# A change to a kernel

A Trainium2 kernel in Tile. Each change is traced through the code before it is run; then its result is given, and at the end why.

## The inputs

From the reference program:

~~~python
D_MODEL = 1024
BATCH = 1
SEQ = 1024
DEPTH = 2
GRID_W = 64
CTX_LEN = 256
HEAD = 64
D_RWKV = D_MODEL // 2
H_RWKV = D_RWKV // HEAD
D_CONV = D_MODEL // 4
D_FOUR = D_MODEL - D_RWKV - D_CONV
FOUR_GROUP = 64
G_FOUR = D_FOUR // FOUR_GROUP
LORA_W = 64
LORA_A = 64
LORA_G = 128
D_RWKV_IN = 3 * D_RWKV + 2 * LORA_W + 2 * LORA_A + LORA_G
RWKV_SPLITS = (D_RWKV, 2 * D_RWKV, 3 * D_RWKV, 3 * D_RWKV + LORA_W, 3 * D_RWKV + 2 * LORA_W,
               3 * D_RWKV + 2 * LORA_W + LORA_A, 3 * D_RWKV + 2 * LORA_W + 2 * LORA_A)
D_IN = D_RWKV_IN + 3 * D_CONV + D_FOUR
CONV_W = 3
N_GROUPS = 4
EXPERTS_PER_GROUP = 8
N_EXPERTS = N_GROUPS * EXPERTS_PER_GROUP
TOP_K = 2
D_EXPERT = D_MODEL // 2
MOE_BLOCK = 128
RMS_EPS = 1e-6
GN_EPS = 64e-5
kernel_name = "hybrid_rwkv7_shortconv_fourier_hmoe_dit"
_drawn_inputs = setup_inputs
def setup_inputs(seed: int = 0) -> dict:
    key = jax.random.key(seed)
    k = jax.random.split(key, 32)
    f32 = jnp.float32
    L, D = DEPTH, D_MODEL
    def nrm(i, shape, s):
        return jax.random.normal(k[i], shape, f32) * s
    return {
        "x": nrm(0, (BATCH, SEQ, D), 1.0),
        "c": nrm(1, (BATCH, D), 1.0),
        "ctx": nrm(2, (BATCH, CTX_LEN, D), 1.0),
        "c_ctx": nrm(3, (D,), 1.0),
        "ada_w": nrm(4, (L, D, 6 * D), 0.5 * D ** -0.5),
        "ada_b": nrm(5, (L, 6 * D), 0.02),
        "norm1_g": 1.0 + nrm(6, (L, D), 0.05),
        "norm2_g": 1.0 + nrm(7, (L, D), 0.05),
        "w_in": nrm(8, (L, D, D_IN), D ** -0.5),
        "mu_shift": jax.random.uniform(k[9], (L, D_RWKV_IN), f32),
        "decay_w0": jax.random.uniform(k[10], (L, 2, D_RWKV), f32, -6.0, -1.0),
        "decay_w2": nrm(11, (L, 2, LORA_W, D_RWKV), 0.5 * LORA_W ** -0.5),
        "iclr_a0": nrm(12, (L, 2, D_RWKV), 0.1),
        "iclr_a2": nrm(13, (L, 2, LORA_A, D_RWKV), 0.5 * LORA_A ** -0.5),
        "gate_g2": nrm(14, (L, LORA_G, D_RWKV), LORA_G ** -0.5),
        "k_k": 0.85 + nrm(15, (L, D_RWKV), 0.05),
        "k_a": 1.0 + nrm(16, (L, D_RWKV), 0.05),
        "r_k": nrm(17, (L, H_RWKV, HEAD), 0.1),
        "gn_w": 1.0 + nrm(18, (L, D_RWKV), 0.05),
        "gn_b": nrm(19, (L, D_RWKV), 0.02),
        "conv_w": nrm(20, (L, CONV_W, D_CONV), 0.5),
        "conv_gain": 1.0 + nrm(21, (L, D_CONV), 0.05),
        "four_gain": 1.0 + nrm(22, (L, D_FOUR), 0.05),
        "w_out": nrm(23, (L, D, D), D ** -0.5),
        "router_g_w": nrm(24, (L, D, N_GROUPS), D ** -0.5),
        "router_g_b": nrm(25, (L, N_GROUPS), 0.01),
        "router_e_w": nrm(26, (L, D, N_EXPERTS), D ** -0.5),
        "router_e_b": nrm(27, (L, N_EXPERTS), 0.01),
        "exp_gate": nrm(28, (L, N_EXPERTS, D, D_EXPERT), D ** -0.5),
        "exp_up": nrm(29, (L, N_EXPERTS, D, D_EXPERT), D ** -0.5),
        "exp_down": nrm(30, (L, N_EXPERTS, D_EXPERT, D), D_EXPERT ** -0.5),
        "final_g": 1.0 + nrm(31, (D,), 0.05),
    }
def setup_inputs(seed=0):
    import zlib
    import numpy as np
    out = dict(_drawn_inputs(seed))
    spreads = {}
    factors = {'decay_w2': 4.782,
     'iclr_a0': 5.141,
     'k_a': 2.698,
     'gn_w': 4.719,
     'gn_b': 7.865,
     'conv_gain': 3.537,
     'four_gain': 3.595,
     'router_g_b': 20.278,
     'router_e_b': 21.201,
     'norm2_g': 2.686}
    for name, (base, spread) in spreads.items():
        noise = np.random.default_rng([zlib.crc32(name.encode()), seed]).standard_normal(out[name].shape)
        drawn = base * np.exp(spread * noise) if base else spread * noise
        out[name] = __import__('jax').numpy.asarray(drawn.astype(out[name].dtype))
    for name, factor in factors.items():
        out[name] = (out[name] * factor).astype(out[name].dtype)
    return out
~~~

## The kernel

This version passes the check below. Parts that the changes do not touch are left out, as marked.

~~~python
import math
import numpy as np
from contextlib import contextmanager, nullcontext
import concourse.bass as bass
import concourse.tile as tile
import concourse.bacc as bacc
from concourse import mybir
F32 = mybir.dt.float32
F32R = mybir.dt.float32r
I32 = mybir.dt.int32
U32 = mybir.dt.uint32
AF = mybir.ActivationFunctionType
OP = mybir.AluOpType
AX = mybir.AxisListType
PSUM = bass.MemoryType.PSUM
DRAM = bass.MemoryType.DRAM
P = 128
D = 1024
L = 1024
LC = 256
T = L + LC
NT = T // P
# ... lines 23 to 28 left out
C = 64
NCH = T // C
# ... lines 31 to 42 left out
HT, HC = T // 2, NCH // 2
# ... lines 44 to 47 left out
for _n, _w in (("g1", 8), ("mu", 15), ("w0", 8), ("a0", 8), ("kk", 4), ("ka", 4), ("rk", 4), ("gnw", 4),
# ... lines 49 to 52 left out
class Pace:
    def __init__(self, tc):
        self.tc, self.points, self.left, self.later, self.last = tc, [], 0.0, [], None
        self.open = False
    HOLD = 1e9
    def go(self):
        if self.cost == self.HOLD:
            self.left = 0.0
# ... lines 61 to 64 left out
    def point(self, mm, weight):
        self.points.append((mm.ins, weight))
# ... lines 67 to 80 left out
    def feed(self, n):
        points, self.points = self.points, []
        total = sum(w for _, w in points)
        for ins, w in points:
            self.left += w * n / total
            first = True
            while self.cost is not None and self.left > self.cost / 2:
                self.left -= self.cost
# ... lines 89 to 94 left out
class K:
    def __init__(self, tc, a):
        self.tc, self.nc, self.a = tc, tc.nc, a
    def vec(self, n, i=0, w=None):
        o, ww = VOFF[n]
        return self.vt[:, o + i:o + i + (w or 1)]
# ... lines 101 to 105 left out
        return self.sp.tile(shape, dt, name="hl", bufs=NH)
# ... lines 107 to 122 left out
        before = {}
# ... lines 124 to 130 left out
    def split(self, hi, lo, src, eng=None):
        nc = self.nc
        nc.scalar.activation(hi, src, AF.Copy)
        (eng or nc.vector).tensor_tensor(lo, src, hi.bitcast(F32), op=OP.subtract)
    def consts(self, pool):
        nc, a = self.nc, self.a
        self.ident = pool.tile([P, P], F32, name="ident")
        nc.sync.dma_start(self.ident, a["ident"])
# ... lines 139 to 166 left out
    def ada(self, cols, wt, bt, ps, dst=None):
        nc, a = self.nc, self.a
        st = {}
        part = [slice(32 * q, 32 * q + 2) for q in range(2 * len(cols))]
        half = [(l, slice(c0 + q * 512, c0 + (q + 1) * 512)) for l, c0 in cols for q in range(2)]
        def loads(k):
            ws = []
            for l, c0 in cols:
                ws.append(wt())
                nc.sync.dma_start(ws[-1], a["ada_w"][l, k * P:(k + 1) * P, c0:c0 + 1024])
            if k == KD - 1:
                st["b"] = bt()
                for p, (l, cs) in zip(part, half):
                    nc.sync.dma_start(st["b"][p, :], a["ada_b"][l, cs][None, :].to_broadcast([2, 512]))
            return ws
        def work(k, ws):
            if k == 0:
                st["ps"] = ps()
            for q, p in enumerate(part):
                nc.tensor.matmul(st["ps"][p, :], self.cc[:, k, :], ws[q // 2][:, q % 2 * 512:q % 2 * 512 + 512],
                                 start=(k == 0), stop=(k == KD - 1))
# ... lines 188 to 190 left out
            for q, (p, (l, cs)) in enumerate(zip(part, half)):
                nc.vector.tensor_tensor(b[p, :], st["ps"][p, :], b[p, :], op=OP.add)
                if dst is None:
# ... lines 194 to 196 left out
                for j in range(4):
                    nc.tensor.matmul(pt[:, 2 * j:2 * j + 2], b[p, j * P:(j + 1) * P], self.ident[p, p], start=True,
                                     stop=True)
                nc.vector.tensor_copy(dst[:, 4 * q:4 * q + 4].rearrange("p q s -> p (q s)"), pt[:, :8])
        return [(lambda k=k: loads(k), lambda ws, k=k: work(k, ws)) for k in range(KD)]
    def norm_tile(self, xt, sp, n=D):
# ... lines 203 to 207 left out
        nc.scalar.activation(sd, ss, AF.Sqrt, bias=self.eps[:, 0:1], scale=1.0 / n)
        r = sp.tile([P, 1], F32, name="nrm_r")
        nc.vector.reciprocal(r, sd)
        return r
    def begin(self, l):
        tc, nc = self.tc, self.nc
        self.hp = tc.alloc_tile_pool(name="hp", bufs=1, reuse_waits="tile")
        self.hh = self.hp.tile([P, KD, T], F32R, name="hh")
        self.hl_ = self.hp.tile([P, KD, T], F32R, name="hl")
        self.n1 = tc.alloc_tile_pool(name="n1", bufs=2, reuse_waits="tile")
        self.n1p = tc.alloc_tile_pool(name="n1p", bufs=2, space=PSUM, reuse_waits="tile")
        self.am = self.n1.tile([P, 8, 2], F32, name="am", bufs=1)
        self.vt = self.vts[l]
        self.pre = {}
    def begun(self):
        self.n1p.release()
        self.n1.release()
    def weights(self, l, j):
        hp = self.hp
        wr = hp.tile([P, KD, P], F32, name="wr")
        self.nc.sync.dma_start(wr, self.a["w_in"][l, j])
        wh = hp.tile([P, KD, P], F32R, name="wh", bufs=2)
        wl = hp.tile([P, KD, P], F32R, name="wl", bufs=2)
        self.split(wh, wl, wr)
        return wh, wl
    def scales(self):
        nc = self.nc
        nc.vector.scalar_tensor_tensor(self.am, self.mc[:, 8:16], 1.0,
                                       self.vec("g1", 0, 8)[:, :, None].to_broadcast([P, 8, 2]),
                                       op0=OP.add, op1=OP.mult)
    def norm1(self, t0, xs):
        nc = self.nc
        n, w = len(xs), 1 if t0 < 2 else 0
        for k in range(KD):
            ps = self.n1p.tile([P, 512], F32, name="n1ps", bufs=4)
            for i, xn in enumerate(xs):
                nc.tensor.transpose(ps[:, i * P:(i + 1) * P], xn[:, k * P:(k + 1) * P], self.ident)
            hf = self.n1.tile([P, 512], F32, name="hf", bufs=3)
            if k % 2:
                nc.scalar.activation(hf[:, :n * P], ps[:, :n * P], AF.Identity, bias=self.mc[:, k, w:w + 1],
                                     scale=self.am[:, k, w:w + 1])
            else:
                nc.vector.tensor_scalar(hf[:, :n * P], ps[:, :n * P], self.am[:, k, w:w + 1],
                                        self.mc[:, k, w:w + 1], op0=OP.mult, op1=OP.add)
            sl = slice(t0 * P, (t0 + n) * P)
            self.split(self.hh[:, k, sl], self.hl_[:, k, sl], hf[:, :n * P], nc.gpsimd if k % 4 == 3 else None)
    def start(self, x):
        nc, tc = self.nc, self.tc
        self.begin(0)
        wp = tc.alloc_tile_pool(name="ad", bufs=2, side="right", reuse_waits="tile")
        pp = tc.alloc_tile_pool(name="adp", bufs=1, space=PSUM, reuse_waits="tile")
        w_a = lambda: wp.tile([P, 1024], F32, name="w", bufs=10)
        p_a = lambda: pp.tile([P, 512], F32, name="ps", bufs=2)
        b_a = lambda: wp.tile([P, 512], F32, name="b", bufs=2)
        mc = self.ada([(0, 0), (0, D)], w_a, b_a, p_a, self.mc)
        xs = []
        for t in range(NT):
            xt = wp.tile([P, D], F32, name="xt", bufs=NT)
            nc.sync.dma_start(xt, x[t * P:(t + 1) * P, :])
            r = self.norm_tile(xt, wp)
            nc.vector.tensor_scalar(xt, xt, r, None, op0=OP.mult)
            xs.append(xt)
            if t == 1:
                for loads, work in mc:
                    work(loads())
                self.scales()
        for j in (12, 13):
            self.pre[j] = self.weights(0, j)
        for t0, n in ((0, 2), (2, 4), (6, 4)):
            self.norm1(t0, xs[t0:t0 + n])
        for p in (pp, wp):
            p.release()
        self.begun()
    def inproj(self, l, last):
        nc, tc, a = self.nc, self.tc, self.a
        t0_, ns = (2, 1) if last else (0, 2)
        tl = slice(t0_ * P, T)
        hh, hl = self.hh, self.hl_
        sp = tc.alloc_tile_pool(name="ip", bufs=1, reuse_waits="tile")
        un = tc.alloc_tile_pool(name="un", bufs=1, side="right", reuse_waits="tile")
        pp = tc.alloc_tile_pool(name="ipp", bufs=1, space=PSUM, reuse_waits="tile")
        qp = tc.alloc_tile_pool(name="ipq", bufs=1, space=PSUM, reuse_waits="tile")
        up = tc.alloc_tile_pool(name="unp", bufs=1, space=PSUM, side="right", reuse_waits="tile")
# ... lines 291 to 298 stand in the diff
        rst = un.tile([P, HT], F32, name="rst")
        nc.vector.memset(rst, 1.0)
        nc.vector.memset(rst.rearrange("q (u t) -> q u t", t=C)[:, :, 0:1], 0.0)
        msk = un.tile([P, 2, 2, P], F32, name="msk")
        nc.sync.dma_start(msk, a["amask"])
        w2 = un.tile([P, 512], F32, name="w2")
        a2 = un.tile([P, 512], F32, name="a2")
        nc.sync.dma_start(w2, a["decay_w2"][l])
        nc.sync.dma_start(a2, a["iclr_a2"][l])
        zs = sp.tile([P, T], F32, name="zs")
        nc.gpsimd.memset(zs, 0.0)
        bk_ = [up, 2]
        def bank():
            return bk_[0].tile([P, 1024], F32, name="ps1", bufs=bk_[1])
        def project(j, use, ctx=True):
            wh, wl = self.pre.pop(j) if j in self.pre else self.weights(l, j)
            for c0, n in NCK if ctx else NCK[1:]:
                ps = None
                for k in range(KD):
                    for i, (w, h) in enumerate(((wh, hh), (wh, hl), (wl, hh))):
                        with (yield n / 512):
                            if ps is None:
                                ps = pp.tile([P, 512], F32, name="pb", bufs=2)
                                pace.open = True
                            mm = nc.tensor.matmul(ps[:, :n], w[:, k, :], h[:, k, c0:c0 + n], start=(k == 0 and i == 0),
                                                  stop=(k == KD - 1 and i == 2))
                        pace.last = mm.ins
                use(ps[:, :n], slice(c0, c0 + n))
                pace.open = False
                between()
        tags = ["X", "X", "gt", "zt", "ar", "bk"]
        def w_a():
            tags.append(tags.pop(0))
            return un.tile([P, D], F32, name=tags[-1], bufs=2 if tags[-1] == "X" else 1)
        adas, loaded = [], []
        for c0 in (2 * D, 4 * D):
            adas += self.ada([(l, c0), (l, c0 + D)], w_a, lambda: un.tile([P, 512], F32, name="kd", bufs=2),
                             lambda: qp.tile([P, 512], F32, name="pq"))
        def between():
            while adas and len(loaded) < 3:
                loads, work = adas.pop(0)
                loaded.append((work, loads()))
            if loaded:
                work, ws = loaded.pop(0)
                work(ws)
        def evac(new):
            dst = []
            def use(ps, sl):
                if not dst:
                    dst.append(new())
                nc.scalar.activation(dst[0][:, sl], ps, AF.Copy)
            return dst, use
        def times(dst):
            return lambda ps, sl: nc.vector.tensor_tensor(dst[:, sl], dst[:, sl], ps, op=OP.mult)
        def shifted(j, name, bufs=1, ctx=True):
            dst, use = evac(lambda: (un if name == "la" else sp).tile([P, T], F32, name=name, bufs=bufs))
            yield from project(j, use, ctx)
            z = dst[0]
            zl = z[:, LC:].rearrange("p (r c) -> p r c", c=64)
            sl = zs[:, LC:].rearrange("p (r c) -> p r c", c=64)
            nc.sync.dma_start(sl[0:P:4, :, 1:], zl[0:P:4, :, :-1])
            nc.sync.dma_start(sl[1:P:4, :, :-1], zl[1:P:4, :, 1:])
            nc.sync.dma_start(zs[2:P:4, LC + 64:], z[2:P:4, LC:T - 64])
            nc.sync.dma_start(zs[3:P:4, LC:T - 64], z[3:P:4, LC + 64:])
            if ctx:
                nc.sync.dma_start(zs[0:P:2, 1:LC], z[0:P:2, :LC - 1])
                nc.sync.dma_start(zs[1:P:2, :LC - 1], z[1:P:2, 1:LC])
            else:
                nc.gpsimd.memset(z[:, :LC], 0.0)
            ts = slice(0, T) if ctx else slice(LC, T)
            nc.scalar.activation(z[:, ts], z[:, ts], AF.Copy, scale=om[:, j:j + 1])
            nc.vector.scalar_tensor_tensor(z[:, ts], zs[:, ts], self.vec("mu", j), z[:, ts], op0=OP.mult, op1=OP.add)
            return z
        def norms(p, k):
            sq = sp.tile([P, T], F32, name="v")
            nc.scalar.activation(sq, k, AF.Square, scale=self.vec("kk", p))
            def late():
                ps = qp.tile([P, 512], F32, name="pl")
                for t in range(NT):
                    with pace.after() if t == 0 else nullcontext():
                        nc.tensor.matmul(ps[:, 2 * t:2 * t + 2], sq[:, t * P:(t + 1) * P], self.hsel2, start=True,
                                         stop=True)
                inv = sp.tile([P, NT, 2], F32, name="inv", bufs=2)
                invf = inv.rearrange("q t e -> q (t e)")
                nc.scalar.activation(invf, ps[:, :2 * NT], AF.Sqrt)
                nc.vector.tensor_scalar(invf, invf, 1e-12, None, op0=OP.max)
                nc.vector.reciprocal(invf, invf)
# ... lines 386 to 397 stand in the diff
        cv = lambda t, hf: t[:, hf * HT:(hf + 1) * HT].rearrange("q (c t) -> q c t", t=C)
        flat = lambda v: v.rearrange("q c t -> q (c t)")
        def gates(p, hf, d, lw, la):
            t0 = hf * HT
            hs = slice(64 * d, 64 * d + 64)
            sg = un.tile([P, HC, C], F32, name="sg")
            aa = un.tile([P, HC, C], F32, name="aa")
            for i, (w, src, dst) in enumerate(((w2, lw, sg), (a2, la, aa))):
                ps = bank().rearrange("q (h t) -> q h t", h=2)[:, :, :320]
                for q in range(2):
                    mm = nc.tensor.matmul(ps[:, q], w[hs, p * P:(p + 1) * P],
                                          src[hs, t0 + 320 * q:t0 + 320 * (q + 1)], start=True, stop=True)
# ... lines 410 to 416 stand in the diff
            Ei = un.tile([P, HC, C], F32, name="Ei")
            nc.scalar.activation(E, sg, AF.Exp, scale=-CC)
            nc.scalar.activation(Ei, sg, AF.Exp, scale=CC)
            return aa, E, Ei
        def factors(p, hf, d, r, k, kk, g, kds):
            aa, E, Ei = g
            rev = slice(None, None, -1) if d else slice(None)
# ... lines 424 to 440 stand in the diff
            else:
                nc.vector.tensor_tensor(ar[:, 0, :, 1:], kk[:, :, C - 2::-1], E[:, :, :0:-1], op=OP.mult)
# ... lines 443 to 455 stand in the diff
                ps = bank().rearrange("q (e c s t) -> q e c s t", e=2, s=2, t=C)
# ... lines 457 to 463 stand in the diff
                    mv = msk[:, d, e].rearrange("q (s t) -> q s t", s=2)
                    nc.vector.tensor_tensor(Xs[e][:, :, c0:c0 + n].rearrange("q s c t -> q c s t"), ps[:, e, :n],
                                            mv[:, None].to_broadcast([P, n, 2, C]), op=OP.mult)
            for e in range(2):
                h, o = half(e), half(1 - e)
                X = Xs[e]
                sn = "q s (n c) t -> q (s n) (c t)"
                for v, rows in ((ar[h], h), (X[o], o)):
                    nc.sync.dma_start(self.rlD[d][e][img, rows, p, :].rearrange("m q x -> q m x"),
                                      v.rearrange(sn, c=2))
                nc.sync.dma_start(self.abD[d][hf * 5:hf * 5 + 5, h, 1, p, :].rearrange("n q x -> q n x"),
                                  X[h, 1].rearrange("q (n c) t -> q n (c t)", c=2))
                m = (2 * place[p, hf, d] + e) * HC
                nc.sync.dma_start(self.mats(self.gD, m, HC), X[h, 0])
# ... lines 478 to 485 stand in the diff
                ch = slice(hf * HC + c0, hf * HC + c0 + n)
                nc.sync.dma_start(self.btD[d][ch, :, p, :].rearrange("c q x -> q c x"), bt[:, :n])
        def inverse(u0, n, eng, new=None):
            j0, n = u0 * 4 * HC, n * 4 * HC
            if new is None:
                gt, tmp = (un.tile([P, w], F32, name=name)[:n] for w, name in ((1024, "gt"), (256, "tmp")))
            else:
                gt = new()[:n]
                gt, tmp = gt[:, :1024], gt[:, 1024:1280]
            gt = gt.rearrange("q (i a) -> q i a", a=32)
            nc.sync.dma_start(gt, self.diag(self.gD, j0, n))
            nc.gpsimd.memset(gt.rearrange("q s t -> q (s t)")[:, 0:1024:33], 1.0)
            for j in range(30, 0, -1):
                w = 31 - j
                tv = tmp[:, :j * w].rearrange("q (i a) -> q i a", a=w)
                eng.tensor_tensor(tv, gt[:, 0:j, j:j + 1].to_broadcast([n, j, w]),
                                  gt[:, j:j + 1, j + 1:32].to_broadcast([n, j, w]), op=OP.mult)
                eng.tensor_tensor(gt[:, 0:j, j + 1:32], gt[:, 0:j, j + 1:32], tv, op=OP.add)
            def finish():
                if new is None:
                    xt = un.tile([P, 32, 32], F32, name="zt")[:n]
                    nc.scalar.activation(xt, gt.rearrange("q i a -> q a i"), AF.Copy)
                    nc.sync.dma_start(self.diag(self.gD, j0, n), gt)
                else:
                    xs = [qp.tile([P, 512], F32, name=name)[:n].rearrange("q (a i) -> q a i", i=32)
                          for name in ("pq", "pl")]
                    for x, sl in zip(xs, (slice(0, 16), slice(16, 32))):
                        nc.scalar.activation(x, gt[:, :, sl].rearrange("q i a -> q a i"), AF.Copy)
                    nc.sync.dma_start(self.diag(self.gD, j0, n), gt)
                    xt = gt
                    for x, sl in zip(xs, (slice(0, 16), slice(16, 32))):
                        nc.scalar.activation(xt[:, sl], x, AF.Copy)
                nc.sync.dma_start(self.diag(self.xD, j0, n), xt)
            return finish
        def merge(u, new, bank="pq"):
            p, hf, d = places[u]
            mt = new()
            AM = mt[:, :HC * C].rearrange("q (u t) -> q u t", t=C)
            XP = mt[:, HC * C:HC * C + HC * 32].rearrange("q (u t) -> q u t", t=32)
            ro = [(slice(64 * e, 64 * e + 32), slice(64 * e + 32, 64 * e + 64)) for e in range(2)]
            lo, hi = slice(0, 32), slice(32, 64)
            for e, (r, o) in enumerate(ro):
                m = (2 * u + e) * HC
                nc.sync.dma_start(AM[64 * e:64 * e + 64], self.mats(self.gD, m, HC))
                nc.sync.dma_start(XP[r], self.mats(self.xD, m, HC)[lo, :, lo])
            def work(ctx):
                for st in range(2):
                    pq = qp.tile([P, 512], F32, name=bank)[:, :HC * 32].rearrange("q (u t) -> q u t", t=32)
                    for c in range(HC):
                        for r, o in ro:
                            with ctx:
                                if st == 0:
                                    mm = nc.tensor.matmul(pq[o, c, :], AM[r, c, hi], XP[r, c, :], start=True, stop=True)
                                else:
                                    mm = nc.tensor.matmul(pq[r, c, :], XP[o, c, :], AM[o, c, hi], start=True, stop=True)
                            ctx = nullcontext()
                    pace.point(mm, W_MERGE)
                    for e, (r, o) in enumerate(ro):
                        if st == 0:
                            nc.scalar.activation(XP[o], pq[o], AF.Copy)
                        else:
                            nc.scalar.activation(AM[r, :, hi], pq[r], AF.Copy)
                nc.sync.dma_start(self.abD[d][hf * 5:hf * 5 + 5, :, 0, p, :].rearrange("n q x -> q n x"),
                                  AM.rearrange("q (n c) t -> q n (c t)", c=2))
            return work
        def values(p):
            zo = yield from shifted(8 + p, "v")
            nc.sync.dma_start(self.vT[p], zo)
            def late():
                for t0 in range(0, NT, 4):
                    n = min(4, NT - t0)
                    ps = qp.tile([P, 512], F32, name="pl").rearrange("q (t e d) -> q t e d", e=2, d=C)
                    for t in range(n):
                        with pace.after() if t == 0 else nullcontext():
                            nc.tensor.transpose(ps[:, t].rearrange("q e d -> q (e d)"),
                                                zo[:, (t0 + t) * P:(t0 + t + 1) * P], self.ident)
                    vt = un.tile([P, 4, 2, C], F32, name="bt", bufs=2)
                    nc.scalar.activation(vt[:, :n], ps[:, :n], AF.Copy)
                    for e in range(2):
                        nc.sync.dma_start(self.vE[e][t0 * P:(t0 + n) * P, p * C:(p + 1) * C].rearrange(
                            "(t q) d -> q t d", q=P), vt[:, :n, e, :])
            pace.defer(Q_LATE, late)
        def conv(i):
            dst, use = evac(lambda: sp.tile([P, T], F32, name="r", bufs=2))
            yield from project(17 + i, use, not last)
            z = dst[0]
            yield from project(19 + i, times(z), not last)
            y = sp.tile([P, T], F32, name="k", bufs=2)
            nc.vector.tensor_scalar(y[:, tl], z[:, tl], self.vec("cw", 2 + i), None, op0=OP.mult)
            for s0, n in SEG[1:] if last else SEG:
                nc.vector.scalar_tensor_tensor(y[:, s0 + 1:s0 + n], z[:, s0:s0 + n - 1], self.vec("cw", i),
                                               y[:, s0 + 1:s0 + n], op0=OP.mult, op1=OP.add)
                nc.vector.scalar_tensor_tensor(y[:, s0:s0 + n - 1], z[:, s0 + 1:s0 + n], self.vec("cw", 4 + i),
# ... lines 579 to 587 left out
        def conv_norm(ys):
            ys, sq = zip(*ys)
            yield from pause(Q_NORM[0])
            ps = bank()
# ... lines 592 to 595 left out
            inv = sp.tile([P, NT, 2], F32, name="inv", bufs=2).rearrange("q t e -> q (t e)")[:, t0_:NT]
            nc.scalar.activation(inv, ps[:, t0_:NT], AF.Sqrt, bias=self.eps[:, 0:1], scale=1.0 / 256)
            nc.vector.reciprocal(inv, inv)
            yield from pause(Q_NORM[1])
            for c0 in range(t0_, NT, 5):
                n = min(5, NT - c0)
                ps = bank()
                for t in range(n):
                    nc.tensor.matmul(ps[:, t * P:(t + 1) * P], inv[:, c0 - t0_ + t:c0 - t0_ + t + 1].to_broadcast([P, P]),
                                     self.ident, start=True, stop=True)
                sl = slice(c0 * P, (c0 + n) * P)
                for i in range(2):
                    nc.vector.scalar_tensor_tensor(ys[i][:, sl], ys[i][:, sl], self.vec("cg", i), ps[:, :n * P],
# ... lines 609 to 611 left out
        def spill(i):
            dst, use = evac(lambda: sp.tile([P, T], F32, name="v"))
            yield from project(21 + i, use, not last)
            nc.sync.dma_start(self.fD[i][:, tl], dst[0][:, tl])
        def fourier(i):
# ... lines 617 to 631 left out
            for t0 in range(0, nt, 4):
                ps = bank()
# ... lines 634 to 638 left out
                nc.scalar.activation(xc[:, t0:t0 + n].rearrange("q t s c -> q (t s c)"), ps[:, :256 * n], AF.Copy)
            nc.sync.dma_start(self.xcD[:, :nt, :, i * P:(i + 1) * P].rearrange("q t s c -> q (t s) c"),
                              xc[:, :nt].rearrange("q t s c -> q (t s) c"))
            ps = bank()
# ... lines 643 to 645 left out
            nc.scalar.activation(xe[:, :ns].rearrange("q s c -> q (s c)"), ps[0:1, :P * ns], AF.Copy)
# ... lines 647 to 679 left out
        units = [(p, hf, d) for p in range(2) for hf in range(2) for d in range(2)]
# ... lines 681 to 687 left out
        zt = lambda: un.tile([P, 1024], F32, name="zt")
        x2 = lambda: un.tile([P, 1024], F32, name="X", bufs=2)
        by_l = lambda: sp.tile([P, T], F32, name="lw")
        prev, merging = None, None
        for u, (p, hf, d) in enumerate(units):
# ... lines 693 to 696 left out
            g = gates(p, hf, d, *lw)
            if prev is not None:
                attn(*prev)
            if u % 2 == 0:
                kk, kds = heads(p, hf, rks[p][1], invs[p]), []
            prev = (p, hf, d) + factors(p, hf, d, *rks[p], kk, g, kds)
# ... lines 703 to 713 left out
        mg = [merge(9 + i, new, ("pq", "pl")[i % 2]) for i, new in enumerate((x2, x2, lambda: un.tile([P, 1024], F32, name="bk")))]
# ... lines 715 to 721 left out
        un.release()
# ... lines 723 to 743 left out
    def fourier2(self, last, sp, pp):
# ... lines 745 to 759 left out
        def finish(ps_u, v, m, n=2):
            d = sp.tile([P, 2, 256], F32, name="fd", bufs=2)
            if v is None:
                nc.scalar.activation(d[:m, :n].rearrange("q s c -> q (s c)"), ps_u, AF.Copy)
            else:
                nc.scalar.activation(d[:m, 1], ps_u, AF.Copy)
# ... lines 766 to 772 left out
            nc.scalar.activation(r[:m, :n], ss[:m, :n], AF.Sqrt, bias=self.eps[:m, 0:1], scale=1.0 / 256)
            nc.vector.reciprocal(r[:m, :n], r[:m, :n])
            for i in range(n):
                nc.scalar.activation(d[:m, i], d[:m, i], AF.Copy, scale=r[:m, i:i + 1])
            return d
        def middle(_):
# ... lines 779 to 791 left out
            for i in range(2):
                nc.vector.tensor_scalar(mid[:, :ns, i], ps[:, :ns, i], self.vec("fg", i), None, op0=OP.mult)
# ... lines 794 to 799 left out
        def rows(s, lt, dt):
# ... lines 801 to 815 left out
            for q in range(2):
                for i in range(2):
                    nc.tensor.transpose(pt[:, q, i], d[:, q, i * P:(i + 1) * P], self.ident)
            last = lt == n - 1
            lo = 1 if lt == 0 else 0
            w = P - lo
            fz = self.ld([P, 2, 2, P + 1], F32)
            for i in range(2):
                nc.vector.tensor_scalar(fz[:, 0, i, :P], pt[:, 0, i], self.vec("fg", i), None, op0=OP.mult)
                rv = pt[:, 1, i, P - 1:0:-1] if lo else pt[:, 1, i, ::-1]
                nc.vector.tensor_scalar(fz[:, 1, i, 1:1 + w], rv, self.vec("fg", i), None, op0=OP.mult)
# ... lines 827 to 856 left out
    def scan(self, l, last):
        nc, a = self.nc, self.a
        sp, pp = self.sc, self.scp
# ... lines 860 to 865 left out
        def half(e):
            return slice(64 * e, 64 * e + 64)
        def load(d, n):
# ... lines 869 to 871 left out
            for e in range(2):
                RL = ld([P, 2, 4, 2, C], F32)
# ... lines 874 to 877 left out
            AB = ld([P, 2, 4, 2, C], F32)
            nc.sync.dma_start(AB.rearrange("q s p c t -> q (s p c t)"), self.abD[d][hg].rearrange("q s p x -> q (s p x)"))
            ABs[d, n] = AB
            BT = ld([P, 2, 4, 2, C], F32)
# ... lines 882 to 887 left out
        def values(d, n):
            VS = self.st([P, 2, 2, 4, C], F32)
            VSs[d, n] = VS
            t0 = 2 * seq[d][n] * C
            for e in range(2):
                nc.sync.dma_start(VS[half(1 - e), :, e].rearrange("q c p d -> q c (p d)"),
                                  self.vE[e][t0:t0 + 2 * C, :].rearrange("(c q) d -> q c d", q=C))
        def step(d, n, i):
            RL, BT, AB = RLs[d, n], BTs[d, n], ABs[d, n]
# ... lines 897 to 899 left out
            VS = VSs[d, n]
            RS = pp.tile([P, 2, 4, C], F32, name="pR", bufs=2)
            YU = pp.tile([P, 2, 4, C], F32, name="pU", bufs=2)
            for p in range(4):
                for e in range(2):
                    mm = nc.tensor.matmul(RS[half(e), 0, p, :], RL[e][:, 0, p, c, :], VS[:, c, e, p, :],
                                          start=(p == 0), stop=True, skip_group_check=True)
            if read:
                for p in range(4):
                    for e in range(2):
                        mm = nc.tensor.matmul(YU[half(e), 0, p, :], RL[e][:, 1, p, c, :], VS[:, c, e, p, :],
                                              start=(p == 0), stop=False, skip_group_check=True)
            self.pace.point(mm, W_SCAN[0])
            RH = sp.tile([P, 4, C], F32, name="RH", bufs=2)
            nc.scalar.activation(RH, RS[:, 0], AF.Copy)
            for p in range(4):
                for e in range(2):
                    h = half(e)
                    mm = nc.tensor.matmul(YU[h, 1, p, :], AB[h, 0, p, c, :], RH[h, p, :],
                                          start=(p == 0 and not read), stop=True, skip_group_check=True)
            self.pace.point(mm, W_SCAN[1])
            for e in range(2):
                nc.scalar.activation(VS[half(e), c, e], YU[half(e), 1], AF.Copy, scale=-1.0)
            nxt = (n, order(d)[1]) if i == 0 else (n + 1, order(d)[0]) if n < 9 else None
            if nxt is not None:
                for p in range(4):
                    for e in range(2):
                        mm = nc.tensor.matmul(RS[half(e), 1, p, :], BT[:, c, p, e, :], VS[:, c, e, p, :],
                                              start=False, stop=True, skip_group_check=True)
                self.pace.point(mm, W_SCAN[2])
# ... lines 930 to 932 left out
                nc.vector.tensor_tensor(ST[d], tm, self.wc[d][:, :, ch:ch + 1].to_broadcast([P, 4, C]), op=OP.mult)
                nc.vector.tensor_copy(VN[half(0), nxt[1], 0], ST[d][half(0)])
                nc.scalar.activation(VN[half(1), nxt[1], 1], ST[d][half(1)], AF.Copy)
            if read:
                for p in range(4):
                    for e in range(2):
                        h = half(e)
# ... lines 940 to 942 left out
                nc.scalar.activation(yt, YU[:, 0], AF.Copy)
# ... lines 944 to 946 left out
        for d in range(2):
            for e in range(2):
                nc.gpsimd.memset(VSs[d, 0][half(e), order(d)[0], e], 0.0)
# ... lines 950 to 964 left out
    def reader(self, l):
        nc, a = self.nc, self.a
        sp, pp = self.sp, self.scp
# ... lines 968 to 971 left out
        for h in range(2):
            for p in range(4):
                hs = slice(64 * h, 64 * h + 64)
                nc.vector.tensor_scalar(blk[hs, p, hs], self.ones[hs, 0:64], self.vec("rk", p)[hs], None, op0=OP.mult)
        def readout(t, early=False):
            tk = slice(t * P, (t + 1) * P)
            pool, name = (self.pp, "pA") if early else (self.scp, "pR")
            bank = lambda: pool.tile([P, 4, P], F32, name=name, bufs=2)
            bufs = [self.ld([P, 2, 512], F32) for _ in range(2)]
            y, yb = (bufs[0][:, d].rearrange("q (e p d) -> q e p d", e=2, p=4) for d in range(2))
            for d, dst in ((0, y), (1, yb)):
                nc.sync.dma_start(dst.rearrange("q e p d -> q e (p d)"), self.yD[d][:, tk].rearrange("e q x -> q e x"))
# ... lines 984 to 996 left out
            nc.gpsimd.tensor_tensor(y, y, mean[:, :, None].to_broadcast([P, 8, C]), op=OP.subtract)
# ... lines 998 to 1000 left out
            nc.scalar.activation(var, var, AF.Sqrt, bias=self.eps[:, 1:2], scale=1.0 / C)
            nc.vector.reciprocal(var, var)
            yn = bufs[0][:, 1].rearrange("q (p e d) -> q p e d", p=4, e=2)
            for e in range(2):
                nc.vector.tensor_tensor(yn[:, :, e, :], y[:, 4 * e:4 * e + 4, :],
                                        var[:, 4 * e:4 * e + 4, None].to_broadcast([P, 4, C]), op=OP.mult)
            ps = bank()
# ... lines 1008 to 1012 left out
            ps = bank()
            for p in range(4):
                nc.tensor.transpose(ps[:, p, :], bufs[0][:, 1, p * P:(p + 1) * P], self.ident)
            for p in range(4):
                nc.scalar.activation(o[:, p, :], ps[:, p, :], AF.Identity, bias=self.vec("gnb", p),
                                     scale=self.vec("gnw", p))
            nc.vector.tensor_tensor(o, o, vv, op=OP.add)
            ps = bank()
# ... lines 1021 to 1037 left out
    def outproj(self, l, last, xin, xmid, hx, readout, ots, route):
        nc, a = self.nc, self.a
        sp, pp = self.sp, self.pp
        def row(src):
            return src[None, :].to_broadcast([P, D])
# ... lines 1043 to 1046 left out
        nc.sync.dma_start(rb, a["router_b"][l][None, :].to_broadcast([P, 36]))
# ... lines 1048 to 1062 left out
        def transposed(src, k4, hT):
            pt = self.scp.tile([P, 4, P], F32, name="pU", bufs=2)
            for k in range(4):
                kk = k4 * 4 + k
                nc.tensor.transpose(pt[:, k, :], src[:, kk * P:(kk + 1) * P], self.ident)
            nc.scalar.activation(hT[:, k4 * 4:k4 * 4 + 4], pt, AF.Copy)
# ... lines 1069 to 1079 left out
        def project(t, ot, md, i, pair, near, at):
            tk = slice(t * P, (t + 1) * P)
# ... lines 1082 to 1087 left out
            for n in range(2):
                fs = slice(n * 512, (n + 1) * 512)
# ... lines 1090 to 1105 left out
            nc.scalar.activation(r, ss, AF.Sqrt, bias=self.eps[:, 0:1], scale=1.0 / D)
# ... lines 1107 to 1139 left out
    def router(self, last, R):
        nc, a = self.nc, self.a
        sp, pp = self.sp, self.pp
# ... lines 1143 to 1146 left out
        S, ids = tl([32], "S"), tl([32], "ids")
# ... lines 1148 to 1152 left out
        def bc(v, w):
            return v.to_broadcast([P, n, w])
        def onehot(vals, w, pre):
# ... lines 1156 to 1159 left out
            ib = iob[:, None, 0:w].to_broadcast([P, n, w])
# ... lines 1161 to 1165 left out
        def route(pair, lg):
# ... lines 1167 to 1174 left out
            V.tensor_tensor(le4, Ex.rearrange("q t (g j) -> q t j g", g=4),
                            goh[:, :, None, :].to_broadcast([P, n, 8, 4]), op=OP.mult)
# ... lines 1177 to 1182 left out
            for c, oh in enumerate((oh1, oh2)):
                V.tensor_tensor(M[:, c].rearrange("q t (g j) -> q t g j", g=4),
                                goh[:, :, :, None].to_broadcast([P, n, 4, 8]),
                                oh[:, :, None, :].to_broadcast([P, n, 4, 8]), op=OP.mult)
# ... lines 1187 to 1190 left out
            nc.tensor.matmul(rk, self.ones, S[:, None].to_broadcast([P, n, 32]), start=True, stop=False)
# ... lines 1192 to 1222 left out
            for c in range(2):
                t2 = tl([n, 32], "t2", bufs=2)
                V.tensor_tensor(t2, M[:, c], io[:, None, 0:32].to_broadcast([P, n, 32]), op=OP.mult)
# ... lines 1226 to 1240 left out
        def finish():
# ... lines 1242 to 1252 left out
            V.tensor_tensor(c9, cnt[:, :, None].to_broadcast([P, 32, 9]), thr[:, None, :].to_broadcast([P, 32, 9]),
# ... lines 1254 to 1264 left out
            V.tensor_tensor(xq, oe[:, None, :].to_broadcast([P, NOV, 32]),
                            io[:, 0:NOV, None].to_broadcast([P, NOV, 32]), op=OP.is_le)
# ... lines 1267 to 1274 left out
            for c in range(2):
                r, e = ra[:, c, t0:], ea[:, c, t0:]
                b9 = tl([m, 9], "b9")
                V.tensor_tensor(b9, r.to_broadcast([P, m, 9]), thr[:, None, :].to_broadcast([P, m, 9]), op=OP.is_ge)
# ... lines 1279 to 1281 left out
                V.tensor_tensor(eq, e.to_broadcast([P, m, 32]), io[:, None, 0:32].to_broadcast([P, m, 32]), op=OP.is_equal)
                V.tensor_tensor(eq, eq, os_[:, None, :].to_broadcast([P, m, 32]), op=OP.mult)
# ... lines 1284 to 1306 left out
    def experts(self, l, hx, yb, R, finish, xmid, t0):
        nc, tc, a = self.nc, self.tc, self.a
        sp, pp = self.sp, self.pp
# ... lines 1310 to 1328 left out
        def cut(x, *pieces, pool=None):
            for i in pieces:
                w = x.w[i // 2][:, i % 2]
                hi, lo = (self.hl(list(w.shape), F32R) for _ in range(2))
                self.split(hi, lo, w, nc.gpsimd if i == pool else None)
                x.cut[i] = hi, lo
        def turn(x, k4):
# ... lines 1336 to 1338 left out
            for k in range(4):
                kk = k4 * 4 + k
                nc.tensor.transpose(pt[:, k, :], x.xg[:, kk * P:(kk + 1) * P], self.ident)
            self.split(x.xT[0][:, k4 * 4:k4 * 4 + 4], x.xT[1][:, k4 * 4:k4 * 4 + 4], pt)
        PASS = ((0, 0), (0, 1), (1, 0))
        def up(x, h):
# ... lines 1345 to 1348 left out
            for k in range(2):
                kk = 2 * h + k
                for o, w in ((x.g, gw), (x.u, uw)):
                    for i, (xi, wi) in enumerate(PASS):
                        nc.tensor.matmul(o, x.xT[xi][:, kk, :], w[wi][:, k, :], start=(kk == 0 and i == 0),
                                         stop=(kk == KD - 1 and i == 2))
# ... lines 1355 to 1359 left out
        def turned(x):
            pt = pp.tile([P, 4, P], F32, name="pm")
            x.h = self.wk([P, 2, 4, P], F32R)
            for f2 in (slice(0, 2), slice(2, 4)):
                for f in range(f2.start, f2.stop):
                    nc.tensor.transpose(pt[:, f, :], x.s[:, f * P:(f + 1) * P], self.ident)
# ... lines 1366 to 1374 left out
        def out(x):
            o = self.wk([P, D], F32)
            for n in range(2):
                nc.scalar.activation(o[:, n * 512:(n + 1) * 512], x.y[n], AF.Copy)
# ... lines 1379 to 1477 left out
    def combine(self, l, last, xmid, yb, R, xout, xts):
        nc, a = self.nc, self.a
        sp, sb = self.n1, self.sb
# ... lines 1481 to 1483 left out
        def row(src):
            r = self.xg()
            nc.sync.dma_start(r, src[None, :].to_broadcast([P, D]))
# ... lines 1487 to 1489 left out
        for t in range(2 if last else 0, NT):
# ... lines 1491 to 1496 left out
            tk = slice(t * P, (t + 1) * P)
# ... lines 1498 to 1502 left out
            nc.scalar.activation(y0, y0, AF.Copy, scale=R["gate"][:, t, 0:1])
# ... lines 1504 to 1509 left out
            nc.scalar.activation(r, ss, AF.Sqrt, bias=self.eps[:, 0:1], scale=1.0 / D)
# ... lines 1511 to 1521 left out
def dft(n, scale):
    k = np.arange(n)
    ang = 2 * np.pi * ((k[:, None] * k[None, :]) % n) / n
    return (np.cos(ang) * scale), (np.sin(ang) * scale)
def host(inputs):
    f = lambda v: np.ascontiguousarray(np.asarray(v), dtype=np.float32)
    I = {k: np.asarray(v) for k, v in inputs.items()}
# ... lines 1529 to 1546 left out
    A['ident'] = np.eye(128, dtype=np.float32)
# ... lines 1548 to 1561 left out
    I = {k: np.asarray(v) for k, v in inputs.items()}
# ... lines 1563 to 1576 left out
    I = {k: np.asarray(v) for k, v in inputs.items()}
# ... lines 1578 to 1590 left out
def trace(tc, a, out):
# ... lines 1592 to 1625 left out
    for l in range(DEPTH):
# ... lines 1627 to 1673 left out
        if last:
            k.n1 = tc.alloc_tile_pool(name="n1", bufs=2, reuse_waits="tile")
# ... lines 1676 to 1698 left out
~~~

## The check

Each version is built for the chip and then run in the instruction-level simulator with its race detector on. The run must end, and the outputs must be finite and agree with the reference within bounds. A version can fail by a data race, a semaphore race, a deadlock, NaN or inf, wrong values, a read of memory that it has not written, or a refusal by the build. The simulator fills memory that was never written with NaN and refuses most reads of bytes that still belong to an earlier tile. Tile gives a tile its slot at its first write; tiles of one tag take their slots in the order in which the code first writes them, while other ready work may be reordered; a deadlock over slots is found when the kernel is built. The race detector takes semaphore waits and drains, with what follows from them, as order. Queue order serves between TensorE's matmuls and transposes, except in the row-tile case below; on another engine it does not order a compute instruction's write after an earlier compute instruction's read, whatever the distance. It also counts as data races, when nothing orders them, two engines on one PSUM bank and 32-partition quadrant, reads included; two matmuls from different row tiles of one tiling mode into one bank and quadrant; and two Pool instructions in which different Q7 cores both read or both write the same 16 partitions, the cores being counted from each operand's start partition. A wait on an engine's compute instruction covers its earlier compute instructions. Most reads of SBUF or PSUM bytes last written under another tensor's name are refused, padding included.

## Change 1, to the kernel above

~~~diff
--- before.py
+++ after.py
@@ -291,8 +291,10 @@
         pace = Pace(tc)
         om = sp.tile([P, 15], F32, name="om")
         nc.vector.tensor_scalar(om, self.vec("mu", 0, 15), -1.0, 1.0, op0=OP.mult, op1=OP.add)
+        hka = sp.tile([P, 4], F32, name="hka")
+        nc.vector.tensor_scalar(hka, self.vec("ka", 0, 4), 0.5, None, op0=OP.mult)
         oka = sp.tile([P, 4], F32, name="oka")
-        nc.vector.tensor_scalar(oka, self.vec("ka", 0, 4), -1.0, 1.0, op0=OP.mult, op1=OP.add)
+        nc.vector.tensor_scalar(oka, self.vec("ka", 0, 4), -0.5, 1.0, op0=OP.mult, op1=OP.add)
         wah = sp.tile([P, 2, 8], F32, name="wah")
         nc.vector.tensor_scalar(wah[:, 0], self.vec("w0", 0, 8), 0.5, None, op0=OP.mult)
         nc.vector.tensor_scalar(wah[:, 1], self.vec("a0", 0, 8), 0.5, None, op0=OP.mult)
@@ -386,12 +388,12 @@
                 invs.append(inv)
             pace.defer(Q_LATE, late)
         def heads(p, hf, k, inv):
-            kk = un.tile([P, HT], F32, name="kk", bufs=2)
-            nc.gpsimd.tensor_copy(kk.rearrange("q (t e d) -> q t e d", e=2, d=64),
-                                 inv[:, 5 * hf:5 * hf + 5, :, None].to_broadcast([P, 5, 2, 64]))
+            kk = un.tile([P, HT], F32, name="kk")
             ps = bank()
             for t in range(5):
-                nc.tensor.matmul(ps[:, t * P:(t + 1) * P], kk[:, t * P:(t + 1) * P], self.ident, start=True, stop=True)
+                for e in range(2):
+                    nc.tensor.matmul(ps[64 * e:64 * e + 64, t * P:(t + 1) * P],
+                                     inv[:, 5 * hf + t, e:e + 1].to_broadcast([P, 64]), self.ident, start=True, stop=True)
             nc.vector.scalar_tensor_tensor(kk, k[:, hf * HT:(hf + 1) * HT], self.vec("kk", p), ps[:, :HT],
                                            op0=OP.mult, op1=OP.mult)
             return kk.rearrange("q (c t) -> q c t", t=C)
@@ -410,7 +412,8 @@
                 pace.point(mm, W_GATE[i])
                 nc.scalar.activation(flat(dst).rearrange("q (h t) -> q h t", h=2), ps, AF.Tanh,
                                      bias=wah[:, i, 4 * d + p:4 * d + p + 1], scale=0.5)
-                nc.vector.tensor_scalar(dst, dst, 0.5, 0.5, op0=OP.mult, op1=OP.add)
+                if i == 0:
+                    nc.scalar.activation(dst, dst, AF.Copy, bias=0.5, scale=0.5)
             rev = slice(None, None, -1) if d else slice(None)
             nc.vector.tensor_tensor_scan(flat(sg)[:, rev], rst, flat(sg)[:, rev], 0.0, op0=OP.mult, op1=OP.add)
             E = un.tile([P, HC, C], F32, name="E")
@@ -424,17 +427,16 @@
             e0 = 0 if d else C - 1
             nc.vector.tensor_copy(self.wc[d][:, p, hf * HC:(hf + 1) * HC], E[:, :, e0])
             kd = un.tile([P, HC, C], F32, name="kd", bufs=2)
-            nc.scalar.activation(kd, aa, AF.Identity, bias=oka[:, p:p + 1], scale=self.vec("ka", p))
+            nc.scalar.activation(kd, aa, AF.Identity, bias=oka[:, p:p + 1], scale=hka[:, p:p + 1])
             nc.vector.tensor_tensor(kd, kd, cv(k, hf), op=OP.mult)
             kds.append(kd)
-            nc.vector.tensor_tensor(aa, aa, Ei, op=OP.mult)
+            nc.vector.scalar_tensor_tensor(aa, aa, 1.0, Ei, op0=OP.add, op1=OP.mult)
             ar = un.tile([P, 2, HC, C], F32, name="ar")
-            bk = un.tile([P, HC, 2, C], F32, name="bk")
-            lo, hi = slice(0, 64), slice(64, 128)
-            nc.gpsimd.tensor_tensor(bk[hi, :, 0, :], kd[hi], Ei[hi], op=OP.mult)
-            nc.gpsimd.tensor_tensor(bk[hi, :, 1, :], kk[hi, :, rev], aa[hi, :, rev], op=OP.mult)
-            nc.vector.tensor_tensor(bk[lo, :, 1, :], kd[lo], Ei[lo], op=OP.mult)
-            nc.vector.tensor_tensor(bk[lo, :, 0, :], kk[lo, :, rev], aa[lo, :, rev], op=OP.mult)
+            bk = un.tile([P, HC, 3, C], F32, name="bk")
+            for e in range(2):
+                h = slice(64 * e, 64 * e + 64)
+                nc.vector.tensor_tensor(bk[h, :, 2 - 2 * e], kd[h], Ei[h], op=OP.mult)
+            nc.vector.scalar_tensor_tensor(bk[:, :, 1], kk[:, :, rev], 0.5, aa[:, :, rev], op0=OP.mult, op1=OP.mult)
             if d == 0:
                 nc.vector.tensor_tensor(ar[:, 0, :, 1:], kk[:, :, 1:], E[:, :, :C - 1], op=OP.mult)
                 nc.vector.tensor_copy(ar[:, 0, :, 0:1], kk[:, :, 0:1])
@@ -443,13 +445,14 @@
                 nc.vector.tensor_copy(ar[:, 0, :, 0:1], kk[:, :, C - 1:C])
             nc.vector.tensor_tensor(ar[:, 1], cv(r, hf), E, op=OP.mult)
             if len(kds) == 2:
-                nc.gpsimd.tensor_tensor(kds[0], kds[0], kds[1], op=OP.add)
-                nc.gpsimd.tensor_tensor(kds[0], kds[0], cv(r, hf), op=OP.mult)
+                nc.vector.tensor_tensor(kds[0], kds[0], kds[1], op=OP.add)
+                nc.vector.tensor_tensor(kds[0], kds[0], cv(r, hf), op=OP.mult)
                 nc.sync.dma_start(self.prD[p][:, hf * HT:(hf + 1) * HT], flat(kds[0]))
             return ar, bk
         def attn(p, hf, d, ar, bk):
             GR = ((0, 5), (5, 5))
             half = lambda e: slice(64 * e, 64 * e + 64)
+            left = lambda e, c: bk[half(e), c, 1 - e:3 - e].rearrange("q s t -> q (s t)")
             img = slice(hf * HC, (hf + 1) * HC)
             Xs = [un.tile([P, 2, HC, C], F32, name="X", bufs=2) for _ in range(2)]
             for c0, n in ((0, 4), (4, 3), (7, 3)):
@@ -457,7 +460,7 @@
                 for c in range(n):
                     for e in range(2):
                         h = half(e)
-                        mm = nc.tensor.matmul(ps[:, e, c], bk[h, c0 + c].rearrange("q s t -> q (s t)"), ar[h, :, c0 + c, :],
+                        mm = nc.tensor.matmul(ps[:, e, c], left(e, c0 + c), ar[h, :, c0 + c, :],
                                               start=True, stop=True)
                 pace.point(mm, W_ATTN)
                 for e in range(2):
@@ -478,8 +481,10 @@
             for c0, n in GR:
                 ps = bank()
                 for c in range(n):
-                    mm = nc.tensor.transpose(ps[:, c * P:(c + 1) * P], bk[:, c0 + c].rearrange("q s t -> q (s t)"),
-                                             self.ident)
+                    for e in range(2):
+                        h = half(e)
+                        mm = nc.tensor.matmul(ps[:, c * P + 64 * e:c * P + 64 * e + 64], left(e, c0 + c),
+                                              self.ident[h, h], start=True, stop=True)
                 pace.point(mm, W_ATTN)
                 bt = un.tile([P, 5, P], F32, name="bt", bufs=2)
                 nc.scalar.activation(bt[:, :n].rearrange("q c t -> q (c t)"), ps[:, :n * P], AF.Copy)
~~~

### Trace

**Step 1. The hunks.**
- H1: adds `hka = 0.5*ka` ([P,4], pool `sp`); `oka` becomes `1 - 0.5*ka`.
- H2 (`heads`): `kk` goes from bufs=2 to the pool default 1. The GpSimd broadcast copy is removed. The five matmuls become ten, each writing `ps[64e:64e+64, t*128:(t+1)*128]` of a `ps1` tile from a broadcast column of `inv`.
- H3 (`gates`): the `0.5*x+0.5` step is kept for `sg` only and moves to ScalarE; `aa` stays a raw tanh.
- H4 (`factors`): `kd` uses `hka`; `aa` becomes `(aa+1)*Ei`; `bk` grows from [P,10,2,64] to [P,10,3,64]; its writes are all on VectorE.
- H5: the two `kds` operations move from GpSimd to VectorE; `left(e, c)` is a new view of `bk`.
- H6: the attention matmul takes `left(e, c0+c)` as its stationary operand.
- H7: each full transpose of `bk` becomes two matmuls, e = 0 and 1, into columns `c*P+64e` of a `ps1` tile, with `self.ident[h, h]` as moving operand.

**Step 2. H1, H3, H4: is the algebra kept?** Let th be the tanh, so the sigmoid is a = 0.5·th + 0.5. The old `kd` was a·ka + 1 − ka = 0.5·ka·th + 1 − 0.5·ka. The new one is `th*hka + oka`, the same value. The old second factor was kk·a·Ei. The new one is `(kk*0.5) * ((th+1)*Ei)`, again kk·a·Ei. `kd` is read from `aa` before `aa` is overwritten, in the same code order as before, and Tile tracks that write-after-read on the tile. `hka` is written at the top of `inproj`, ahead of any `factors` call. The values agree up to rounding.

The new ScalarE line is `AF.Copy, bias=0.5, scale=0.5`, both immediates. The Trainium skill, "ScalarE: Activation LUTs", gives scale and bias as immediates or pointers for an ACTIVATE. Whether the builder accepts a float bias with `Copy` is not shown by the printed lines, so a small refusal risk stays open.

**Step 3. H2: does `ps` hold the same numbers?** Old: lhsT was `kk[:, tile]` with entry [token, (e,d)] = inv[token, 5hf+t, e], so out[(e,d), token] was that value. New: lhsT is [128 tokens, 64], every column inv[token, 5hf+t, e], and the output lands on partitions 64e..64e+63. The result is identical. Both operands start at partition 0 with K = 128, so both matmuls are row tile 0; they differ in column tile only. t = 0..3 fill columns 0..511 (first bank), t = 4 fills 512..639 (second bank). e = 0 writes quadrants 0 and 1, e = 1 quadrants 2 and 3. Each matmul has start and stop set, so nothing accumulates and cleared bits do no harm. All 640 columns of `ps[:, :HT]` are written on all 128 partitions before the read.

**Step 4. H2: can one `kk` slot deadlock?** At u = 0 `heads` writes kk; `factors` reads it at u = 0 and u = 1; at u = 2 `heads` writes the next one. In printed order all readers of the old tile are VectorE instructions in `factors`, issued before the new first write, which is now the VectorE `scalar_tensor_tensor`. Those readers need nothing from u = 2. No cycle arises in the printed part of the loop; other lines of it, and those that add the remaining units, are left out.

**Step 5. H4, H6: the layout of `bk`.** Slot 1 holds kk·a on all partitions. For e = 0, slot 2 holds kd·Ei on partitions 0..63; for e = 1, slot 0 holds it on 64..127. `left(0, c)` reads slots 1:3, giving (kk·a, kd·Ei), which matches the old `bk[lo]`. `left(1, c)` reads slots 0:2, giving (kd·Ei, kk·a), matching the old `bk[hi]`. Slot 0 of the low half and slot 2 of the high half are never written, and neither view reads them. Each view is 128 contiguous elements. In H6 the two row tiles write `ps[:, e, c]`, and e steps 512 fp32 columns, one whole bank, so they stay apart as before.

**Step 6. Space and tags.** `bk` grows from 1280×4 = 5120 B to 1920×4 = 7680 B per partition, plus 2560 B. `kk` drops one 640×4 = 2560 B slot. Pool `un` is unchanged in total; `hka` adds one padded small tile. The other users of tag "bk" are [P,1024] tiles of 4096 B and still fit. The full total cannot be formed from the printed lines.

**Step 7. H5.** Both operands start at partition 0 in SBUF. The DMA to `prD` now waits on a VectorE instruction. The two `kd` slots are read earlier in VectorE order by the `bk` writes. This closes without a finding.

**Step 8. H7: values.** For e, lhsT is [64, 128] on partitions 64e.., the moving operand `ident[h, h]` is a 64×64 identity, and the output is [128 (s t), 64]. Column `c*128+64e+j` receives partition 64e+j of `bk`, which is what the transpose produced. All `n*P` = 640 columns are written.

**Step 9. H7: which tiles and banks do the pairs use?** The Trainium skill, "TensorE: Matmul & The Clock Gate", says the row of the tile position comes from where the operands start in SBUF. For e = 0 both start at partition 0, K = 64: row tile 0. For e = 1 both start at partition 64: row tile 64. Both are 64-row, 128-column matmuls, one tiling mode. Running the loop for c0 = 0:
- c = 0: e = 0 writes columns 0..63, e = 1 columns 64..127, both in the first bank.
- c = 2: columns 256..319 and 320..383, first bank.
- c = 4: columns 512..575 and 576..639, both in the second bank.

Every output spans partitions 0..127, so all four quadrants are shared. Does anything order the pair? The two matmuls are adjacent on the TensorE queue with no instruction between. Their input waits (on `bk`, on the `ps1` slot) refer to other engines, not to the preceding matmul. Tile gives two TensorE instructions queue order only, and the check states that queue order does not serve across row tiles. The Trainium skill, "PSUM — Partial Sum Buffer", says different row tiles may not access one bank at the same time and that software must synchronise them. The old transpose used all 128 rows in one instruction and had no such pair. By comparison, the printed `merge` and `scan` matmuls from different row tiles write different quadrants; H7 does not. This is a bank conflict between two row tiles, present in the first `attn` call and every later one.

**Step 10. Weighing.** The arithmetic, the `bk` layout, the `kk` slot and the space close. A build refusal over the `Copy` bias or the few added bytes is possible and would come earlier, but no printed line establishes it. The conflict of step 9 follows from printed lines and does not depend on the schedule: the e = 0 and e = 1 matmuls at c = 0 write one bank and all four quadrants from row tiles 0 and 64 with no semaphore between them. The forecast is that the build succeeds and the race detector reports a data race in PSUM at the first `attn`.

Verdict before the run: it fails with a data race (chance of passing: 6 in 100).

### Result

The version failed with a data race.

~~~text
PsumBankConflict: PSUM bank conflict (core 0): PE WRITE(ps1_1493) and the earlier PE WRITE(ps1_1493) both use PSUM bank 4, partitions 0-31, and nothing orders them: the earlier instruction is PE instruction #735 and engine PE is only synchronized with PE instructions through #722. PSUM collision: two Tensor Engine matmuls from different row tiles (stationary operands at SBUF partitions 0 and 64, tiling mode 64x128) write the same PSUM bank quadrant (partitions 0-127 and 0-127) without ordering. The PE array runs different row tiles of one tiling mode concurrently; on trn2 this is NRT error 1004 (PSUM_COLLISION) at 4 or more fp32 columns per matmul and silently wrong sums at 1-2 columns.
Prior Instruction I-1494 :  PE Matmult wait:S[DVE_49]>=116 out=[dt.float32@ps1_1493_set:[[1024, 128], [1, 64]]] in=[dt.float32@ident_87_set:[[128, 64], [1, 64]], dt.float32@bk_1347_set+64:[[1920, 64], [1, 128]]] start_tensor_calc=True stop_tensor_calc=True tile_size=(64, 128) tile_position=(0, 0) 
Current Instruction I-1495 :  PE Matmult out=[dt.float32@ps1_1493_set+64:[[1024, 128], [1, 64]]] in=[dt.float32@ident_87_set+8256:[[128, 64], [1, 64]], dt.float32@bk_1347_set+122880:[[1920, 64], [1, 128]]] start_tensor_calc=True stop_tensor_calc=True tile_size=(64, 128) tile_position=(64, 0) 
~~~

## Trying a fix

Step 9 found this fault: instructions I-1494 and I-1495 are the H7 pair for e = 0 and e = 1, row tiles 0 and 64, both writing `ps1_1493` in bank 4 at column offsets 0 and 64. A repair must give each row tile its own bank.

~~~diff
--- before.py
+++ after.py
@@ -484,9 +484,10 @@
                     for e in range(2):
                         h = half(e)
-                        mm = nc.tensor.matmul(ps[:, c * P + 64 * e:c * P + 64 * e + 64], left(e, c0 + c),
+                        mm = nc.tensor.matmul(ps[:, 512 * e + C * c:512 * e + C * c + C], left(e, c0 + c),
                                               self.ident[h, h], start=True, stop=True)
                 pace.point(mm, W_ATTN)
                 bt = un.tile([P, 5, P], F32, name="bt", bufs=2)
-                nc.scalar.activation(bt[:, :n].rearrange("q c t -> q (c t)"), ps[:, :n * P], AF.Copy)
+                nc.scalar.activation(bt[:, :n].rearrange("q c (e t) -> q e c t", e=2),
+                                     ps.rearrange("q (e c t) -> q e c t", e=2, t=C)[:, :, :n], AF.Copy)
                 ch = slice(hf * HC + c0, hf * HC + c0 + n)
                 nc.sync.dma_start(self.btD[d][ch, :, p, :].rearrange("c q x -> q c x"), bt[:, :n])
~~~

Five chunks of 64 columns fill 320 of a bank's 512, so e = 0 stays in the first bank of the `ps1` tile and e = 1 in the second. The copy reads just those columns and restores the old order in `bt`, with three free dimensions on each side. No space is added. Remaining risks are a later fault that this one hid, such as in left-out lines, and rounding; both look small. Chance of passing: 86 in 100.

The patched version passed the check.

The patched version passes and was not run on a chip. The patch cures the fault: the row tiles no longer share a bank, and no wait is added. Every other line of the change stays; only the column placement in `ps` and the order in which the copy reads it differ, and each pair may still overlap. Separate banks are one repair and not, as the text before the patch has it, the only one: a semaphore wait between the two row tiles would also satisfy the rule. The pass covers the hunks together and proves none alone.

## Why change 1 failed

Different row tiles of one tiling mode may not use one bank and quadrant at once, and software must order or separate them; the message and the PSUM page that step 9 cites both give this. Before the change one transpose used all 128 rows, so no pair existed. The attention matmuls pair the same row tiles safely, since `ps[:, e, c]` steps e by a whole bank. A chip would be harmed: each matmul writes 64 fp32 columns, and the message gives error 1004 from 4 up (not run on a chip).

The trace in hindsight. Step 9 decided it and holds. Step 5 writes kk·a where slot 1 holds kk·a·Ei (as step 2 has it), a slip of notation that changes nothing in the layout. The result settles the open doubts: the build accepted `AF.Copy, bias=0.5, scale=0.5` (step 2), found space (step 6) and found no slot cycle on `kk` (step 4). Steps 4 and 6 rested partly on left-out lines and said so. The patch changes only the matmul output in H7 and the copy that reads it, and the patched version passes, which supports steps 2, 3, 5, 7 and 8 in the simulator.

To carry over. Where matmuls whose operands start at different SBUF partitions fall in different row tiles, as when a 128-row TensorE instruction is split, work out the bank (column offset divided by 512 fp32) and the quadrants of each output. Two row tiles of one tiling mode that share both need separate banks, separate quadrants, or a semaphore wait or an explicit drain that orders them.
